# A change to a kernel

A Trainium2 kernel in raw Bass. Each change is traced through the code before it is run; then its result is given, and at the end why.

## The inputs

From the reference program:

~~~python
D_MODEL = 1024
BATCH = 1
SEQ = 256
DEPTH = 2
EPS = 1e-6
CHUNK = 128
RET_HEADS = 4
RET_DK = 256
RET_DV = 512
RET_QK = RET_HEADS * RET_DK
RET_V = RET_HEADS * RET_DV
ROPE_BASE = 10000.0
SSD_INNER = 2 * D_MODEL
SSD_HEADDIM = 64
SSD_HEADS = SSD_INNER // SSD_HEADDIM
SSD_GROUPS = 4
SSD_HPG = SSD_HEADS // SSD_GROUPS
SSD_STATE = 128
SSD_CONV = 4
SSD_BC = SSD_GROUPS * SSD_STATE
SSD_CONV_CH = SSD_INNER + 2 * SSD_BC
D_FF = -(-8 * D_MODEL // (3 * 256)) * 256
IN_SIZES = (RET_QK, RET_QK, RET_V, RET_V, SSD_INNER, SSD_CONV_CH, SSD_HEADS, D_MODEL, D_MODEL)
D_IN = sum(IN_SIZES)
GRID_W = 64
CTX_LEN = 256
N_HEADS = 8
Q_LORA = 256
KV_LORA = 128
QK_NOPE = 64
QK_ROPE = 32
V_HEAD = 64
ATT_WIDTH = N_HEADS * V_HEAD
ATT_SCALE = (QK_NOPE + QK_ROPE) ** -0.5
Q_BLOCK = 128
FOURIER_WIDTH = 256
POOL_WINDOWS = (2, 4, 8, 16)
POOL_GROUP = 64
POOL_WIDTH = POOL_GROUP * len(POOL_WINDOWS)
N_BRANCH = 3
PEER_HEADS = 8
N_KEYS = 128
N_EXPERTS = N_KEYS * N_KEYS
def setup_inputs(seed=0):
    out = dict(first_inputs(seed))
    for name, value in second_inputs(seed + 1).items():
        if name != "x":
            out[name + "_2"] = value
    return out
def setup_inputs(seed=0):
    import zlib
    import numpy as np
    out = dict(_drawn_inputs(seed))
    spreads = {}
    factors = {'d_skip': 4.579,
     'ssd_norm_w': 3.056,
     'ctx_2': 3.904,
     'b_mod_2': 3.782,
     'norm1_g_2': 6.611,
     'norm2_g_2': 35.968,
     'b_gate_2': 8.0,
     'q_norm_g_2': 8.0,
     'kv_norm_g_2': 8.0,
     'pool_scale_2': 8.0,
     'final_g_2': 8.335}
    for name, (base, spread) in spreads.items():
        noise = np.random.default_rng([zlib.crc32(name.encode()), seed]).standard_normal(out[name].shape)
        drawn = base * np.exp(spread * noise) if base else spread * noise
        out[name] = __import__('jax').numpy.asarray(drawn.astype(out[name].dtype))
    for name, factor in factors.items():
        out[name] = (out[name] * factor).astype(out[name].dtype)
    return out
~~~

## The kernel

This version passes the check below. Parts that the changes do not touch are left out, as marked.

~~~python
from contextlib import ExitStack
from itertools import chain, cycle
import concourse.bass as bass
from concourse import mybir
import numpy as np
P = 128
EPS = 1e-6
F32 = mybir.dt.float32
U32 = mybir.dt.uint32
ALU = mybir.AluOpType
ACT = mybir.ActivationFunctionType
AX = mybir.AxisListType
# ... lines 13 to 22 left out
def by2(ap):
    return ap.rearrange("p (a n) -> p a n", a=2)
class Arena:
    def __init__(self, base, start, size):
        self.base, self.start, self.size, self.at = base, start, size, 0
    def get(self, n, shape=None, parts=P):
        assert self.at + n <= self.size, (self.at, n, self.size)
        o = self.start + self.at
        self.at += n
        ap = self.base[0:parts, o:o + n]
        if shape is not None and len(shape) == 2:
            ap = ap.rearrange("p (a b) -> p a b", a=shape[0])
        elif shape is not None and len(shape) == 3:
            ap = ap.rearrange("p (a b c) -> p a b c", a=shape[0], b=shape[1])
        return ap
# ... lines 38 to 43 left out
        self.slot, self.ap, self.before = slot, slot.ap, slot.freed
# ... lines 45 to 48 left out
    def free(self, token):
        self.slot.freed = token
class Ring:
    def __init__(self, slots):
        self.slots, self.at = slots, 0
    def take(self):
        s = self.slots[self.at % len(self.slots)]
        self.at += 1
        return Turn(s)
# ... lines 58 to 60 left out
class Use:
    def __init__(self, bank, full=True):
        self.ap = bank.ap
        self.before = (bank.free_sem, bank.frees) if bank.frees else None
        bank.frees += 1
        self.free = (bank.free_sem, bank.frees)
        if full:
            bank.fulls += 1
            self.full = (bank.full_sem, bank.fulls)
class Banks:
    def __init__(self, banks):
        self.banks, self.at = banks, 0
    def take(self, full=True):
        b = self.banks[self.at % len(self.banks)]
        self.at += 1
        return Use(b, full)
class Rstd:
    def __init__(self, sm, n, at, mul, add, before, ss, var, done):
        self.sm, self.n, self.at, self.mul, self.add = sm, n, at, mul, add
        self.before, self.ss, self.var, self.done = before, ss, var, done
PACES = (0.8, 1.8, 1.5, 0.85, 0.46, 0.76)
A_SIZE = 27648
BIG_N = 53208
SIDE = 8300
class Plan:
    def __init__(self, nc, t, out, ctx):
        self.nc, self.t, self.out, self.ctx = nc, t, out, ctx
        self.items, self.sems, self.counts = [], {}, {}
        self.mods = nc.dram_tensor("mods", [2, 2, 6, 1024], F32, kind="Internal").ap()
        self.big = ctx.enter_context(nc.sbuf_tensor("big", [P, BIG_N], F32))
        aps = [ctx.enter_context(nc.psum_tensor(f"bank{i}", [P, 512], F32))[:, :] for i in range(8)]
        self.bank = [Bank(a, self.sem(f"full{i}"), self.sem(f"free{i}")) for i, a in enumerate(aps)]
        whole = Arena(self.big, 0, BIG_N)
# ... lines 94 to 99 left out
        self.rows = whole.get(192, (2, 96))
        self.mcols = whole.get(192, (4, 48))
        self.gcols = whole.get(64, (8, 8))
        self.X = whole.get(2048, (2, 1024))
# ... lines 104 to 127 left out
    def tick(self, name, by=1):
        self.counts[name] = self.counts.get(name, 0) + by
        return (self.sem(name), self.counts[name])
    def put(self, kind, **args):
        self.items.append((kind, args))
    def load(self, ring, src, n):
        w = ring.take()
        w.dst, w.src = w.ap[:, 0:n], src
        return w
    def rstd_of(self, sm, at, mul, add):
        key = "a" if sm is self.small else "b"
        r = Rstd(sm, 1, at, mul, add, self.stat_end.get(key), self.tick("squares_done"), self.tick("var_done"),
                 self.tick("rstd_done"))
        self.stat_end[key] = r.var
        return r
    def rstd(self, sm, n, mul, add, apart=False):
        key = "a" if sm is self.small else "b"
        before, rs = self.stat_end.get(key), []
        for at in range(n if apart else 1):
# ... lines 147 to 150 left out
    def order(self):
        t = self.t
        rings = [Banks(self.bank[i:i + 2]) for i in (0, 2, 4, 6)]
        self.pa, self.py, self.pa2, self.pb = rings
        self.px, self.ps = Banks(self.bank[0:6]), Banks(self.bank[6:8])
        self.put("consts")
        ar = Arena(self.big, self.A0, BIG_N - self.A0)
        self.wx = [Slot(ar.get(2048), self.sem(f"wx{i}")) for i in range(5)]
# ... lines 159 to 188 left out
                yield step
    def x_stream(self, ar):
        yield from self.first_block()
        yield "alone"
# ... lines 193 to 198 stand in the diff
                                   [side.get(2048) for _ in range(3 if l else 4)], side if l else None)
    def context_stream(self):
        ar = Arena(self.big, self.B0, BIG_N - self.B0)
        few = [Slot(ar.get(2048), self.sem(f"wb{i}")) for i in range(2)]
        mark = ar.at
        yield from self.modulation(self.pb, few, ar)
        ar.at = mark
# ... lines 206 to 210 left out
    def context_keys(self):
        ar = Arena(self.big, BIG_N - SIDE, SIDE)
        hT = ar.get(2048, (8, 256))
        mark = ar.at
        h = ar.get(2048, (2, 1024))
        hT_ok = yield from self.modulate(self.ps, self.smallb, self.C, 1, 1, 0, h, hT, self.side_ok)
        ar.at = mark
        self.ctx_kv_ok = yield from self.apart_keys_values(self.ps, Ring(self.wx), self.smallb, ar, 1, hT, hT_ok,
                                                           self.KC, self.VC)
    def first_block(self):
        put, tick, t = self.put, self.tick, self.t
        sm, X = self.small, self.X
        ar = Arena(self.big, self.A0, A_SIZE)
        hT = ar.get(2048, (8, 256))
        wr = Ring([Slot(ar.get(2048), self.sem(f"wa{i}")) for i in range(3)])
        mem = [ar.get(2048) for _ in range(2)]
        tok1, tok2 = [Ring([Slot(by2(m[:, 1024 * i:1024 * i + 1024])) for i in range(2)]) for m in mem]
        wt = [Slot(m, self.sem(f"wt{i}")) for i, m in enumerate(mem)]
        area = ar.get(6144, (24, 256))
        qk, YT = area[:, 16:24, :], area[:, 0:16, :]
        MT = ar.get(2048, (8, 256))
# ... lines 232 to 240 left out
        early, late = [m.rearrange("p a b -> p (a b)")[:, 0:2048].rearrange("p (t d) -> p t d", t=2) for m in (area, MT)]
        self.x_ok = self.x_ok0 = tick("d_x", 16)
        def stats(tt, hn):
            r = self.rstd_of(sm, tt, 1.0 / 1024, EPS)
            put("row_stats", src=X[:, tt, :], dump=hn[:, tt, :], r=r, ready=self.x_ok if tt else self.x_ok0)
            return r
        def scaled(tt, hn, r):
            done = tick("rows_scaled")
            put("row_scale", src=X[:, tt, :], dst=hn[:, tt, :], by=sm[:, 8 + tt:9 + tt], r=r, done=done)
            return done
# ... lines 251 to 258 left out
        for tt in range(2):
            hT_ok = turn(tt, early, None if tt else rs[0], hs[tt], self.col[0, "nmix"])
            yield 1.5
        for l in range(2):
# ... lines 263 to 272 left out
            def begin(kind, w, u, ready=None):
                put(kind, ws=[w], w=w, u=u, hT=hT, ready=ready)
# ... lines 275 to 531 left out
            def mix_out(tt, b):
                u, two = wide.take(), ws[2 * b:2 * b + 2]
                put("mix_out", ws=[] if tt else two, two=two, u=u, MT=MT, tt=tt, ready=None if tt + b else self.mt_ok,
                    X=X[:, tt, 512 * b:512 * b + 512])
# ... lines 536 to 604 left out
        self.x_ok0 = full_rows(0, r0)
        self.first_r = stats(0, late)
        put("ffn_add", us=us[2:4], X=X[:, 1, :])
        self.x_ok = us[3].free
        self.x_ok = full_rows(1, stats(1, late))
        yield 10
    def modulation(self, banks, few, ar):
        put, tick, t = self.put, self.tick, self.t
        c2, c3 = ar.get(16), ar.get(16)
        bm = Ring([Slot(ar.get(512), self.sem(f"d_bm{i}")) for i in range(2)])
        wr = Ring([Slot(ap, self.sem(f"wm{i}")) for i, ap in enumerate([w.ap for w in few] + [ar.get(2048) for _ in range(5)])])
# ... lines 616 to 662 left out
        self.c_ok, self.b_free = u.free, [u.free]
        put("mods_stored", ready=self.mods_ok)
    def mix_phase(self, banks, wr, sm, ar, l, X, vec, rope_on):
        hT = ar.get(2048, (8, 256))
# ... lines 667 to 671 left out
        mark = ar.at
        h = ar.get(2048, (2, 1024))
        hT_ok = yield from self.modulate(banks, sm, X, l, vec, 0, h, hT)
        ar.at = mark
        yield from self.mixer(banks, wr, sm, ar, l, hT, hT_ok, X, vec, rope_on, cs)
    c_ok = first_r = None
    def modulate(self, banks, sm, X, l, vec, which, h, hT, room=None):
        put, tick = self.put, self.tick
        r0, self.first_r = (None, self.first_r) if vec else (self.first_r, None)
        rs = [r0 or self.rstd_of(sm, 0, 1.0 / 1024, EPS), self.rstd_of(sm, 1, 1.0 / 1024, EPS)]
        ready = self.c_ok if vec else self.x_ok
        for tt in range(1 if r0 else 0, 2):
            put("row_stats", src=X[:, tt, :], dump=h[:, tt, :], r=rs[tt], ready=ready, room=room)
        yield 3
        done = [tick("rows_scaled"), tick("rows_scaled_v")]
# ... lines 687 to 689 left out
        gain, shift = self.gcols[:, 4 * l + 2 * vec + which // 3, :], self.mcols[:, 2 * l + vec, 8 * which:8 * which + 8]
        for tt in range(2):
# ... lines 692 to 702 left out
        put, tick, t = self.put, self.tick, self.t
        gb, sc, sh = memory
# ... lines 705 to 709 left out
        full = (self.sem(lane), self.counts[lane])
        def rows(turned):
            put("mod_gain", gb=gb, sc=sc, loaded=full)
            yield 1.3
            for tt in range(2):
                done = tick("mod_rows")
                put("mod_row", h=h[:, tt, :], gain=sc, sh=sh, ready=turned, done=done)
                yield 2.5
            return done
# ... lines 719 to 722 left out
        args = dict(wt=wt, hT=hT, ready=ready, n=n, u=u, tmp=tmp, r=r, scaled=[self.tick("lowrank_rows"), u.free])
# ... lines 724 to 730 left out
        parts = [banks.take() for _ in range(2)]
        args = dict(n=n, tmp=tmp, dst=dst, gcols=gcols, parts=parts, scaled=scaled)
# ... lines 733 to 735 left out
        put, tick, t = self.put, self.tick, self.t
# ... lines 737 to 765 left out
        put, tick, t = self.put, self.tick, self.t
# ... lines 767 to 786 left out
        for at in range(0, 6, 2):
# ... lines 788 to 797 left out
    def mixer(self, banks, wr, sm, ar, l, hT, hT_ok, X, vec, rope_on, cs):
        put, tick, t = self.put, self.tick, self.t
# ... lines 800 to 804 left out
        early = rope_on
# ... lines 806 to 815 left out
        mark = ar.at
# ... lines 817 to 850 left out
        Q = ar.get(2048, (8, 256), parts=96)
# ... lines 852 to 860 left out
        got = {}
# ... lines 862 to 870 left out
        turned = low["parts"][1].free
# ... lines 872 to 916 left out
        if wide:
            yield from self.beside(fill, 11, attend(), 18)
        else:
            yield from attend()
        if not wide or l == 0:
            ar.at = mark
        if not wide:
            if not early:
# ... lines 925 to 933 stand in the diff
            for b in range(3):
                if wide:
                    sgs.append(got["gate", c, b])
                else:
                    sgs.append(gate(b, c, Turn(sg_slots[b])))
# ... lines 939 to 943 left out
            mixed = tick("mixed")
            put("mix", ws=[w], us=us, srcs=((attT, 0, 4), (fT, 4, 2), (pyT, 6, 2)), sgs=sgs, ty=ty,
                MT=MT[:, 2 * c:2 * c + 2, :], done=mixed, ready=[got["aT"], got["f_ok"], got["py_ok"]] if c == 0 else [])
# ... lines 947 to 952 stand in the diff
            done = tick("token_mixed")
# ... lines 954 to 963 stand in the diff
        ar = kept or ar
        SC1 = ar.get(2048, (8, 256))
        rk = dict(cand=ar.get(256, (16, 16)), oh=ar.get(512, (32, 16)), sv=ar.get(32, (2, 16)), si=ar.get(32, (2, 16)),
                  sf=ar.get(32, (2, 16)), tp=ar.get(16).bitcast(U32), ab=ar.get(32, (2, 16)), ia=ar.get(32, (2, 16)),
                  iot=iot, iot_ok=iot_ok, l=l)
        ix_ok, gates_ok, ended = [[None] * 8 for _ in range(2)], {}, {}
        def rank(tt, h, sc, sc_ok, held=None):
            for p in range(2):
                put("rank_keys", src=sc[:, p, :], vals=rk["sv"][:, p, :], idx=rk["si"].bitcast(U32)[:, p, :],
                    ready=sc_ok if p == 0 else None)
                yield 1.8
            put("rank_pairs", tv=tvs[tt][:, h, :], rk=rk)
            yield 2.6
            ix_ok[tt][h] = tick("index_done")
            put("rank_index", rk=rk, dst=[e[:, tt, 16 * h:16 * h + 16] for e in eix], done=ix_ok[tt][h])
            if held:
                held.free(ix_ok[tt][h])
            yield 4.2
        def gates(tt, g):
# ... lines 983 to 990 left out
        scores = []
        asked = []
        def query(i, w=None):
            ws = [] if w else [self.load(wr, t["wpq"][l, i], 2048)]
            w, u, qt = w or ws[0], b2.take(), qts.take()
            w.free(u.full)
            put("peer_q", ws=ws, w=w, u=u, hT=hT, ready=hT_ok if i == 0 else None)
            asked.append((u, qt))
            ended["hT"] = u.full
        def score(i):
            u, qt = asked[i]
            v, sc = b2.take(), SC0.take()
            qt.free(v.full)
# ... lines 1004 to 1018 stand in the diff
            first = ranks(tiles=(0,))
            for i in range(9):
                if i < 8:
                    query(i)
                    yield 7
                    score(i)
# ... lines 1025 to 1031 stand in the diff
        h2 = ar.get(2048, (2, 1024))
        act, gat = ar.get(256, (2, 128)), ar.get(256, (2, 128))
        eix = [ar.get(256, (2, 128)).bitcast(U32) for _ in range(indices)]
        iot = ar.get(16)
        gl = ar.get(128 if vec else 32)
        iot_ok = tick("d_iota_c" if vec else "d_iota_x", 16)
        put("load_iota_c" if vec else "load_iota", dst=iot, done=iot_ok, before=[ready])
        mark = ar.at
        hT = ar.get(2048, (8, 256))
        keys = ar.get(2048, (16, 128))
        keys_ok = tick("d_keys_c" if vec else "d_keys_x", 16)
        put("load_keys_c" if vec else "load_keys", dst=keys, src=t["keys"][l], done=keys_ok, before=[ready])
        hT_ok = yield from self.modulate(banks, sm, X, l, vec, 3, h2, hT)
        return ar, mark, h2, act, gat, eix, gl, hT, hT_ok, keys, dict(keys=keys, keys_ok=keys_ok, iot=iot, iot_ok=iot_ok)
    def peer_c(self, banks, wr, sm, start, size, gslots, l, X):
        put, tick, t = self.put, self.tick, self.t
        got = yield from self.peer_queries(banks, sm, start, size, l, X, 1, self.c_ok, 2)
        ar, mark, h2, act, gat, eix, gl, hT, hT_ok, keys, rest = got
        m3 = ar.at
        kept = Arena(self.big, start + size - 3248, 3248)
        rows = self.modulated_rows(l, 1, 3, "norm2", h2, [ar.get(1024) for _ in range(3)], self.b_free)
        rows_ok = yield from rows(hT_ok)
        ar.at = m3
# ... lines 1055 to 1061 stand in the diff
        m5, m5_ok = wr.slots[wr.at % 2], tick("d_m5_c", 16)
        put("load_row", dst=m5.ap[:, 0:1024], src=self.mods[l, 1, 5:6, :].to_broadcast([P, 1024]), done=m5_ok, before=[m5.freed])
        assert ar.at <= size - 3248
        ar.at = mark
        free = []
# ... lines 1067 to 1070 left out
        second = ranks(tiles=(1,))
# ... lines 1072 to 1076 left out
        for n, (kind, tt, k) in enumerate(steps):
# ... lines 1078 to 1106 left out
            yield 1.5
        end = tick("peer_added")
        put("peer_add", m5=m5.ap[:, 0:1024], loaded=m5_ok, acc=h2, X=X, done=end)
        self.c_ok, self.b_free = end, [end]
# ... lines 1111 to 1147 stand in the diff
            put("load_row", dst=fw, src=t["fnorm"][1].to_broadcast([P, 1024]), done=fw_ok, before=[self.x_ok])
        by_pe = [[Use(banks.banks[2 * tt + i]) for i in range(2)] for tt in range(2)]
        pairs, free = [], []
        def more(ap, freed=None):
            s = Slot(ap, self.sem(f"pair{len(pairs)}"))
            s.count, s.freed = self.pair_counts.get(len(pairs), 0), freed
            pairs.append(s)
# ... lines 1155 to 1162 stand in the diff
            more(w.ap, w.freed)
            lent.append((w, pairs[-1]))
        lend(self.wx[3])
        lend(self.wx[4])
        for ap in places[-2:]:
            more(ap, rows_ok)
# ... lines 1169 to 1186 left out
        def rows_up(tt, rows, args):
            ok = tick("act_done")
# ... lines 1189 to 1212 left out
        at = 0
        for n, (tt, k) in enumerate(steps):
# ... lines 1215 to 1257 left out
def group(pe, o, pairs):
    n = len(pairs)
    for i, (a, b) in enumerate(pairs):
        last = pe.matmul(o, a, b, start=(i == 0), stop=(i == n - 1))
    return last
def tokens_first(pe, u, wt, hT, n=256, tiles=(0, 1)):
    o = by2(u.ap[:, 0:2 * n])
    for tt in tiles:
        last = group(pe, o[:, tt, :], [(hT[:, k, tt * P:tt * P + P], wt[:, k, 0:n]) for k in range(hT.shape[1])])
    return last
def channels_first(pe, u, wt, hT, blocks=(0, 1)):
    o = by2(u.ap)
    for i in blocks:
        last = group(pe, o[:, i, :], [(wt[:, k, i * P:i * P + P], hT[:, k, :]) for k in range(hT.shape[1])])
    return last
def turned(u, n):
    return u.ap[:, 0:n * P].rearrange("p (n t) -> p n t", n=n)
def tensor_program(pe, p):
    ident, umask, ones = p.ident, p.umask, p.ones
    def opened(u):
        if u.before:
            pe.wait_ge(*u.before)
    def k8(w):
        return w.dst.rearrange("p (k n) -> p k n", k=8)
# ... lines 1282 to 1290 left out
        for _ in range(n):
            pe.matmul(u.ap[:, 0:256], ident, p.masks, start=True, stop=True)
    def row_turn(src, us, ready, r=None, **_):
# ... lines 1294 to 1306 left out
        tokens_first(pe, u, k8(ws[0]), hT, n=32).then_inc(u.full[0], 1)
# ... lines 1308 to 1333 left out
        tokens_first(pe, u, k8(w), hT, tiles=(0,))
    def tokens_ended(w, u, hT):
        tokens_first(pe, u, k8(w), hT, tiles=(1,)).then_inc(u.full[0], 1)
# ... lines 1337 to 1342 left out
        for tt, u in enumerate(us):
# ... lines 1344 to 1355 left out
        for h, d, ok, y in ys:
# ... lines 1357 to 1397 left out
        wk = w.dst.rearrange("p (k n) -> p k n", k=16)
        opened(u)
        for ok in ready:
# ... lines 1401 to 1405 left out
        wk = w.dst.rearrange("p (k n) -> p k n", k=16)
        for ok in ready:
# ... lines 1408 to 1425 left out
        wk = by2(w.dst)
# ... lines 1427 to 1440 left out
        for i, (w, done) in enumerate(zip(three, dones)):
# ... lines 1442 to 1469 left out
    def col_turn(h, us, done, r=None, **_):
# ... lines 1471 to 1481 left out
        for ok in ready or ():
            pe.wait_ge(*ok)
        pe.wait_ge(*ws[0].full)
        tokens_first(pe, u, wt, hT, n=n).then_inc(u.full[0], 1)
    def low_turn(n, tmp, parts, scaled, **_):
        for tt, v in enumerate(parts):
# ... lines 1488 to 1509 left out
        for tt, u in enumerate(vu):
# ... lines 1511 to 1525 left out
    def att_score(q, pairs, h, u, ready, **_):
        opened(u)
        for ok in ready:
            pe.wait_ge(*ok)
# ... lines 1530 to 1545 left out
    def fourier(ws, u, ua, uf, hT, zfT, AB, **_):
# ... lines 1547 to 1551 left out
        for tt, v in enumerate(ua):
            opened(v)
            group(pe, v.ap, [(zfT[:, k, tt * P:tt * P + P], FC[:, k, :]) for k in range(2)]).then_inc(v.full[0], 1)
# ... lines 1555 to 1580 left out
    def token_gate(ws, u, hT, **_):
        channel_chunk(u, ws[0], hT)
    def mix(ws, us, srcs, ready, **_):
        wk = k8(ws[0])
        for ok in ready:
            pe.wait_ge(*ok)
        pe.wait_ge(*ws[0].full)
        for u, (src, k0, n) in zip(us, srcs):
            o = by2(u.ap)
            opened(u)
            for m in range(2):
                last = group(pe, o[:, m, :], [(wk[:, k0 + k, m * P:m * P + P], src[:, k, :]) for k in range(n)])
            last.then_inc(u.full[0], 1)
    def token_out(ws, u, MT, ready, **_):
# ... lines 1595 to 1600 stand in the diff
        channel_chunk(u, w, hT)
    def peer_scores(u, qt, keys, i, ready, keys_ok, **_):
        o = by2(u.ap)
        opened(u)
        if keys_ok:
            pe.wait_ge(*keys_ok)
        pe.wait_ge(*ready)
        for tt in range(2):
# ... lines 1609 to 1612 left out
    def up_pe(row, full, d, diag, us, k, done, **_):
# ... lines 1614 to 1623 left out
    kinds = dict(consts=consts, row_turn=row_turn, dt=dt, dt_sums=dt_sums, channels_begun=channels_begun,
                 tokens_begun=tokens_begun, branch_begun=branch_begun, conv_in=conv_in, gate_in=gate_in,
                 xs_turn=xs_turn, group_mask=group_mask, heads=heads, heads_end=heads_end, group_turn=group_turn,
                 v_in=v_in, rope_in=rope_in, scores=scores, score_v=score_v, head_turn=group_turn,
                 branch_gate=branch_gate, branch_out=branch_out, mix_out=mix_out, ffn_in=ffn_in, ffn_begun=ffn_begun, ffn_second=ffn_second,
# ... lines 1629 to 1635 stand in the diff
def vector_program(v, p):
    step_sem = p.sem("vector_step")
    steps = [0]
    def step(inst):
# ... lines 1640 to 1664 left out
    def row_stats(r, **_):
# ... lines 1666 to 1726 left out
        v.scalar_tensor_tensor(conv["dst"], h, 1.0, c, ALU.add, ALU.mult).then_inc(conv["done"][0], 1)
# ... lines 1728 to 1732 left out
        v.scalar_tensor_tensor(gate["dst"], gate["h"].ap, 1.0, by2(u.ap), ALU.add, ALU.mult).then_inc(u.free[0], 1)
# ... lines 1734 to 1755 left out
        for tt in range(2):
# ... lines 1757 to 1790 left out
        for tt, u in enumerate(yp):
# ... lines 1792 to 1798 left out
        to = c.ap[:, 0:256] if c else MT
# ... lines 1800 to 1842 left out
        for ok in ready:
# ... lines 1844 to 1855 left out
        src = turned(u, 4).rearrange("p b (j r) -> p r j b", j=4)[:, 0:2]
# ... lines 1857 to 1868 left out
    def row_scale_v(src, dst, by, r, done):
        v.wait_ge(*r.done)
        v.tensor_scalar(dst, src, by, None, ALU.mult).then_inc(done[0], 1)
    def col_turn_out(us, dst, gain, shift, cols_ok, **_):
        u = us[1]
        v.wait_ge(*cols_ok)
# ... lines 1875 to 1880 left out
    def low_turn_out(n, dst, gcols, parts, **_):
        for tt, u in enumerate(parts):
            v.wait_ge(*u.full)
            v.tensor_tensor(dst[:, :, tt * P:tt * P + P], turned(u, n // P), bc(gcols, P), ALU.mult).then_inc(u.free[0], 1)
# ... lines 1885 to 1903 left out
    def q_up(Q, u2, cs, rt, done, **_):
# ... lines 1905 to 1908 left out
    def load_cs(done, **_):
        v.wait_ge(*done)
    def att_score(nk, u, sm, c, rc, peak, before, **_):
# ... lines 1912 to 1919 left out
    def fourier(ua, AB, **_):
# ... lines 1921 to 1928 left out
    def mix(us, sgs, ty, MT, done, **_):
        for b, (u, (s, s_ok)) in enumerate(zip(us, sgs)):
# ... lines 1931 to 1933 left out
            v.scalar_tensor_tensor(ty if b else MT, s.ap, 1.0, by2(u.ap), ALU.add, ALU.mult).then_inc(u.free[0], 1)
# ... lines 1935 to 1937 left out
            if b == 2:
                v.tensor_tensor(MT, MT, ty, ALU.add).then_inc(done[0], 1)
                v.wait_ge(*done)
    def token_out(u, ty, m2, m2_ok, X, done, **_):
        if m2_ok:
            v.wait_ge(*m2_ok)
        v.wait_ge(*u.full)
        v.scalar_tensor_tensor(ty, by2(u.ap), 0.5, bcm(m2, 2), ALU.mult, ALU.mult).then_inc(u.free[0], 1)
# ... lines 1946 to 1951 stand in the diff
        step(v.max_index(idx[:, 0:8], vals[:, 0:8], src))
        settled()
        step(v.match_replace(src, vals[:, 0:8], src, -3.0e38))
# ... lines 1955 to 1969 left out
    def rank_index(rk, dst, done):
        ab, ia, oh, sf, iot = rk["ab"], rk["ia"], rk["oh"], rk["sf"], rk["iot"]
# ... lines 1972 to 1979 left out
        v.wait_ge(*rk["iot_ok"])
# ... lines 1981 to 2001 left out
    def gates(g3, tv, low, **_):
# ... lines 2003 to 2015 left out
    def gelu(at, u, ag, gat, cubed, **_):
# ... lines 2017 to 2034 left out
    def gelu_all_end(at, u, gat, tanh, done):
# ... lines 2036 to 2038 left out
        v.tensor_tensor(at, u, gat, ALU.mult).then_inc(done[0], 1)
# ... lines 2040 to 2044 left out
    def up(s, by, at, first, ready, chain, done):
        v.wait_ge(*ready)
        v.wait_ge(*s.full)
        if first:
            v.wait_ge(p.sem("rows_read"), rows_read[0])
            v.tensor_scalar(at, s.ap, by, None, ALU.mult).then_inc(done[0], 1)
        else:
            v.wait_ge(*chain)
            v.scalar_tensor_tensor(at, s.ap, by, at, ALU.mult, ALU.add).then_inc(done[0], 1)
# ... lines 2054 to 2076 left out
    def final(X, by, fw, r, loaded, normed, **_):
        v.wait_ge(*loaded)
        v.wait_ge(*r.done)
        v.scalar_tensor_tensor(X, X, by, fw, ALU.mult, ALU.mult).then_inc(normed[0], 1)
    kinds = dict(consts=consts, block_consts=block_consts, row_stats=row_stats, row_turn=row_turn, dt=dt, dt_sums=dt_sums,
                 conv_in=conv_in, conv_end=conv_end, gate_in=gate_in, group_mask=group_mask, heads=heads, group_gate=group_gate, group_stats=group_stats,
                 group_turn=group_turn, rope_in=rope_in, scores=scores, score_v=score_v, head_gate=head_gate,
# ... lines 2084 to 2090 stand in the diff
    for kind, args in p.items:
        if kind in kinds:
            kinds[kind](**args)
def scalar_program(s, p):
# ... lines 2095 to 2105 left out
    def row_stats(src, dump, r, ready, room=None):
        for ok in (ready, room):
            if ok:
                s.wait_ge(*ok)
        squares(r, [src], [dump])
    def row_scale(src, dst, by, r, done, ready=None):
# ... lines 2112 to 2115 left out
        s.activation(dst, src, ACT.Copy, scale=by).then_inc(done[0], 1)
# ... lines 2117 to 2141 left out
    def xs_turn(us, dst, before, **_):
        if before:
            s.wait_ge(*before)
        for u, d in zip(us, dst):
            s.wait_ge(*u.full)
            s.copy(d, turned(u, 2)).then_inc(u.free[0], 1)
# ... lines 2148 to 2181 left out
    def branch_gate(u, s=None, **_):
# ... lines 2183 to 2186 left out
        e.activation(sc.ap, by2(u.ap), ACT.Tanh, scale=0.5).then_inc(u.free[0], 1)
# ... lines 2188 to 2197 left out
    def col_turn_out(us, dst, gain, shift, cols_ok, **_):
        u = us[0]
        s.wait_ge(*cols_ok)
# ... lines 2201 to 2207 left out
    def low_rank_scale(n, u, tmp, r, scaled, **_):
# ... lines 2209 to 2211 left out
        for tt in range(2):
            s.activation(tmp[:, tt, :], o[:, tt, :], ACT.Copy, scale=r.sm[:, 8 + tt:9 + tt]).then_inc(scaled[tt][0], 1)
    def key_rope_out(u, K, **_):
        s.wait_ge(*u.full)
        s.copy(K[64:96, :, :], bcm(u.ap[64:96, 0:256], 8)).then_inc(u.free[0], 1)
    def key_roped(K, rt, turned, done, **_):
        s.wait_ge(*turned)
        s.copy(K[64:96, :, :], bcm(rt[64:96, 0, :], 8)).then_inc(done[0], 1)
    def kv_up(K, ku, at, **_):
        for j, u in enumerate(ku, at):
            s.wait_ge(*u.full)
            s.copy(K[0:64, 2 * j:2 * j + 2, :], by2(u.ap[0:64, :])).then_inc(u.free[0], 1)
    def q_up(Q, u, **_):
        s.wait_ge(*u.full)
        s.copy(Q, by2(u.ap[0:96, :])).then_inc(u.free[0], 1)
# ... lines 2227 to 2230 left out
    def att_turn(dst, u, **_):
        s.wait_ge(*u.full)
        s.copy(dst, turned(u, 4)).then_inc(u.free[0], 1)
    def att_turnp(nk, u, pt, **_):
# ... lines 2235 to 2237 left out
        s.copy(pt.ap[:, 0:nk, :], turned(u, nk)).then_inc(u.free[0], 1)
    def att_score(nk, u, p, sm, c, peak, **_):
# ... lines 2240 to 2244 left out
    def fourier(u, uf, zfT, fT, **_):
        s.wait_ge(*u.full)
        s.copy(zfT, by2(u.ap)).then_inc(u.free[0], 1)
        s.wait_ge(*uf.full)
        s.copy(fT, by2(uf.ap)).then_inc(uf.free[0], 1)
    def pool(u, zp, **_):
        s.wait_ge(*u.full)
        s.copy(zp, by2(u.ap)).then_inc(u.free[0], 1)
    def token_gate(u, bias, s=None, **_):
        sc = s
        if sc.before:
            e.wait_ge(*sc.before)
        e.wait_ge(*u.full)
        for m in range(2):
            last = e.activation(sc.ap[:, m, :], by2(u.ap)[:, m, :], ACT.Tanh, scale=0.5, bias=bias[m])
        last.then_inc(u.free[0], 1)
    def peer_q_out(u, qt, **_):
        if qt.before:
# ... lines 2263 to 2268 stand in the diff
        s.wait_ge(*u.full)
        s.copy(sc.ap.rearrange("p a b -> p (a b)"), u.ap[:, 0:256])
        s.copy(SC1[:, i, :], u.ap[:, 256:512]).then_inc(u.free[0], 1)
    def gates(g3, low, exp, **_):
        s.wait_ge(*low)
        s.activation(g3, g3, ACT.Exp).then_inc(exp[0], 1)
    def gelu(u, cubed, tanh, **_):
# ... lines 2276 to 2280 left out
    def up_pe(d, by, ready, diag, **_):
# ... lines 2282 to 2284 left out
        s.activation(d.ap, p.ident, ACT.Copy, scale=by).then_inc(diag[0], 1)
    e = s
    kinds = dict(consts=consts, row_stats=row_stats, row_scale=row_scale, dt=dt, conv_in=conv_in, conv_end=conv_end, gate_in=gate_in,
                 xs_turn=xs_turn, heads=heads, group_stats=group_stats, v_in=v_in, score_v=score_v, head_turn=head_turn,
# ... lines 2289 to 2295 stand in the diff
            kinds[kind](**args)
def gpsimd_program(g, p):
    def consts():
# ... lines 2299 to 2314 left out
    def mod_load(gb, sc, sh, srcs, loaded, before):
        for ok in before:
            g.wait_ge(*ok)
        for dst, src in zip((gb, sh, sc), srcs):
            g.dma_start(dst, src).then_inc(loaded[0], 16)
    def load_iota(dst, done, before):
        g.wait_ge(*before[0])
        g.dma_start(dst, p.t["iota16"]).then_inc(done[0], 16)
    def load_keys(dst, src, done, before):
# ... lines 2324 to 2331 left out
def sync_program(q, p):
# ... lines 2333 to 2355 left out
    def mods_stored(ready):
        for ok in ready:
            q.wait_ge(*ok)
    def mod_load(gb, sc, sh, srcs, loaded, before):
        for ok in before:
            q.wait_ge(*ok)
# ... lines 2362 to 2442 left out
def chunks(w, n=256):
    L, K, N = w.shape
# ... lines 2445 to 2524 left out
~~~

## The check

Each version is built for the chip and then run in the instruction-level simulator with its race detector on. The run must end, and the outputs must be finite and agree with the reference within bounds. A version can fail by a data race, a semaphore race, a deadlock, NaN or inf, wrong values, a read of memory that it has not written, or a refusal by the build. The simulator fills memory that was never written with NaN and refuses most reads of bytes that still belong to an earlier tile. The race detector takes semaphore waits and drains, with what follows from them, as order. Queue order serves between TensorE's matmuls and transposes, except in the row-tile case below; on another engine it does not order a compute instruction's write after an earlier compute instruction's read, whatever the distance. It also counts as data races, when nothing orders them, two engines on one PSUM bank and 32-partition quadrant, reads included; two matmuls from different row tiles of one tiling mode into one bank and quadrant; and two Pool instructions in which different Q7 cores both read or both write the same 16 partitions, the cores being counted from each operand's start partition. A wait on an engine's compute instruction covers its earlier compute instructions. Most reads of SBUF or PSUM bytes last written under another tensor's name are refused, padding included.

## Change 1, to the kernel above

~~~diff
--- before.py
+++ after.py
@@ -193,6 +193,7 @@
         for l in range(2):
             ar.at = self.xmark
             yield from self.mix_phase(self.px, Ring(self.wx), self.small, ar, l, self.X, 0, True)
+            self.wx = self.wx[4:] + self.wx[:4]
             side = Arena(self.big, BIG_N - SIDE, SIDE)
             yield from self.peer_x(self.px, self.small, self.A0 + self.xmark, BIG_N - self.A0 - self.xmark - SIDE, l,
                                    self.X, iter(()) if l else self.context_keys(),
@@ -925,9 +926,11 @@
                 zfT, AB, fT, zp, poT, pyT = mixed_buffers()
                 yield from spectral()
             sg_slots = [Slot(ar.get(512, (2, 256))) for _ in range(3)]
-        ty = ar.get(512, (2, 256))
-        MT = ar.get(2048, (8, 256))
-        m2 = ar.get(1024)
+        room = ar
+        if not vec:
+            room = Arena(self.big, BIG_N - SIDE, SIDE)
+            room.at = 4096
+        MT, m2, ty = room.get(2048, (8, 256)), room.get(1024), room.get(512, (2, 256))
         mixed = None
         for c in range(4):
             sgs = []
@@ -947,6 +950,10 @@
             yield
         m2_ok = tick("d_m2_c" if vec else "d_m2_x", 16)
         put("load_row", dst=m2, src=self.mods[l, vec, 2:3, :].to_broadcast([P, 1024]), done=m2_ok, before=[got["aT"]])
+        if not vec:
+            assert wr.at % 5 == 0 and wr.slots == self.wx, wr.at
+            self.mixed, self.tile_out = mixed, self.tiles_out(banks, wr, l, X, MT, m2, m2_ok, ty, mixed)
+            return
         for i in range(4):
             w, u = self.load(wr, t["wout"][l, i], 2048), banks.take()
             w.free(u.full)
@@ -954,10 +961,25 @@
             put("token_out", ws=[w], u=u, MT=MT, ready=None if i else mixed, ty=ty, m2=m2[:, 256 * i:256 * i + 256],
                 m2_ok=None if i else m2_ok, X=X[:, :, 256 * i:256 * i + 256], done=done)
             yield
-        if vec:
-            self.c_ok, self.b_free = done, [done]
-        else:
-            self.x_ok = done
+        self.c_ok, self.b_free = done, [done]
+    def tiles_out(self, banks, wr, l, X, MT, m2, m2_ok, ty, mixed):
+        put = self.put
+        ws = [self.load(wr, self.t["wout"][l, i], 2048) for i in range(4)]
+        put("prefetch", ws=ws)
+        def begin(tt, b):
+            u = Use(banks.banks[2 * tt + b])
+            two = ws[2 * b:2 * b + 2]
+            put("tile_begun", w=two[0], u=u, MT=MT, tt=tt, ready=None if tt + b else mixed)
+            def end():
+                done = self.tick("token_mixed")
+                put("tile_out", w=two[1], u=u, MT=MT, tt=tt, ty=ty.rearrange("p a b -> p (a b)"), m2=m2[:, 512 * b:512 * b + 512],
+                    m2_ok=None if tt + b else m2_ok, X=X[:, tt, 512 * b:512 * b + 512], done=done)
+                if tt:
+                    for w in two:
+                        w.free(u.full)
+                return done
+            return end
+        return begin
     def routing(self, ar, b2, wr, sm, l, vec, hT, hT_ok, keys, keys_ok, iot, iot_ok, tvs, gat, eix, qts, GH, kept=None):
         put, tick, t = self.put, self.tick, self.t
         SC0 = Ring([Slot(ar.get(256, (2, 128))) for _ in range(3 if GH == 8 else 8)])
@@ -1004,15 +1026,34 @@
             put("peer_q_out", u=u, qt=qt)
             put("peer_scores", u=v, qt=qt, keys=keys, i=i, ready=u.free, keys_ok=keys_ok if i == 0 else None)
             put("peer_scores_out", u=v, i=i, sc=sc, SC1=SC1)
-            scores.append((sc, v.free))
+            scores.append((sc, [v.free, v.free]))
             ended["keys"] = v.full
+        def query_tile(tt, w, keys_ok):
+            u, qt = b2.take(), qts.take()
+            if not tt:
+                asked.append(None)
+            put("peer_q_tile", w=w, u=u, hT=hT[:, :, tt * P:tt * P + P], ready=hT_ok[tt])
+            if tt:
+                w.free(u.full)
+            def score_tile():
+                v, sc = b2.take(), scores[0][0] if tt else SC0.take()
+                qt.free(v.full)
+                put("peer_q_tile_out", u=u, qt=qt)
+                put("peer_scores_tile", u=v, qt=qt, keys=keys, ready=u.free, keys_ok=None if tt else keys_ok)
+                put("peer_scores_tile_out", u=v, before=None if tt else sc.before,
+                    dst=SC1[:, 0, :] if tt else sc.ap.rearrange("p a b -> p (a b)"))
+                if tt:
+                    scores[0][1].append(v.free)
+                else:
+                    scores.append((sc, [v.free]))
+            return score_tile
         def ranks(asking=None, tiles=(0, 1)):
             for tt in tiles:
                 for h in range(8):
                     while asking and len(scores) <= h:
                         next(asking)
                     sc, ok = scores[h]
-                    yield from rank(tt, h, by2(SC1[:, h, :]) if tt else sc.ap, ok, None if tt else sc)
+                    yield from rank(tt, h, by2(SC1[:, h, :]) if tt else sc.ap, ok[tt], None if tt else sc)
                     if (h + 1) % GH == 0:
                         yield from gates(tt, h // GH)
         def route():
@@ -1025,7 +1066,7 @@
                 for _ in range(4 if i else 0):
                     yield next(first)
             yield from first
-        return route, query, score, ranks, ix_ok, gates_ok, ended
+        return route, query, score, ranks, ix_ok, gates_ok, ended, query_tile
     def peer_queries(self, banks, sm, start, size, l, X, vec, ready, indices):
         put, tick, t = self.put, self.tick, self.t
         ar = Arena(self.big, start, size)
@@ -1055,7 +1096,7 @@
         qts = Ring([Slot(ar.get(512, (2, 256)))])
         qts.slots[0].freed = rows_ok
         tvs = [kept.get(128, (8, 16)) for _ in range(2)]
-        route, _, _, ranks, ix_ok, gates_ok, _ = self.routing(ar, banks, wr, sm, l, 1, hT, hT_ok, tvs=tvs, gat=gat, eix=eix,
+        route, _, _, ranks, ix_ok, gates_ok, _, _ = self.routing(ar, banks, wr, sm, l, 1, hT, hT_ok, tvs=tvs, gat=gat, eix=eix,
                                                               qts=qts, GH=8, kept=kept, **rest)
         yield from route()
         yield "pace", PACES[3]
@@ -1111,37 +1152,84 @@
     def peer_x(self, banks, sm, start, size, l, X, side, spare, last):
         put, tick, t = self.put, self.tick, self.t
         wr = Ring(self.wx[:3])
-        early = [self.load(wr, t["wpq"][l, i], 2048) for i in range(3)]
-        put("prefetch", ws=early)
-        got = yield from self.peer_queries(banks, sm, start, size, l, X, 0, self.x_ok, 1)
-        ar, mark, h2, act, gat, eix, gl, hT, hT_ok, keys, rest = got
-        eix = eix[0]
+        early = [self.load(wr, t["wpq"][l, 0], 2048)]
+        put("prefetch", ws=early[0:1])
+        ar = Arena(self.big, start, size)
+        h2 = ar.get(2048, (2, 1024))
+        act, gat, eix = ar.get(256, (2, 128)), ar.get(256, (2, 128)), ar.get(256, (2, 128)).bitcast(U32)
+        iot, gl = ar.get(16), ar.get(32)
+        hT = ar.get(2048, (8, 256))
+        keys = ar.get(2048, (16, 128))
+        iot_ok, keys_ok = tick("d_iota_x", 16), tick("d_keys_x", 16)
+        put("load_keys", dst=keys, src=t["keys"][l], done=keys_ok, before=[self.mixed])
+        put("load_iota", dst=iot, done=iot_ok, before=[self.mixed])
         ag = ar.get(32)
         both = ar.get(1024)
         qts = Ring([Slot(both[:, 512 * i:512 * i + 512].rearrange("p (a n) -> p a n", a=2)) for i in range(2)])
         tvs = [ar.get(128, (8, 16)) for _ in range(2)]
-        parts = self.routing(ar, Banks(banks.banks[4:6]), wr, sm, l, 0, hT, hT_ok, tvs=tvs, gat=gat, eix=[eix], qts=qts, GH=1, **rest)
-        _, query, score, ranks, ix_ok, gates_ok, ended = parts
+        hT_ok = []
+        parts = self.routing(ar, Banks(banks.banks[4:6]), wr, sm, l, 0, hT, hT_ok, keys=keys, keys_ok=None, iot=iot, iot_ok=iot_ok,
+                             tvs=tvs, gat=gat, eix=[eix], qts=qts, GH=1)
+        _, query, score, ranks, ix_ok, gates_ok, ended, query_tile = parts
         yield "alone"
         dgs = Ring([Slot(ar.get(128)) for _ in range(5)])
         places = [ar.get(2048) for _ in range((ar.size - ar.at) // 2048)]
+        gain, shift = self.gcols[:, 4 * l + 1, :], self.mcols[:, 2 * l, 24:32]
+        def stats(tt, ready):
+            r = self.rstd_of(sm, tt, 1.0 / 1024, EPS)
+            put("row_stats", src=X[:, tt, :], dump=h2[:, tt, :], r=r, ready=ready)
+            return r
+        def scaled(tt, r, ready):
+            done = tick("rows_scaled")
+            put("row_scale", src=X[:, tt, :], dst=h2[:, tt, :], by=sm[:, 8 + tt:9 + tt], r=r, done=done, ready=ready)
+            us = [Use(banks.banks[i]) for i in range(2)]
+            return dict(h=h2[:, tt, :], us=us, dst=hT[:, :, tt * P:(tt + 1) * P], done=done, gain=gain, shift=shift,
+                        cols_ok=self.cols_ok)
+        def turned(args):
+            put("col_turn_out", **args)
+            hT_ok.append([u.free for u in args["us"]])
+        begin = self.tile_out
+        begin(0, 0)()
+        x_ok0 = begin(0, 1)()
+        r0 = stats(0, x_ok0)
+        begin(1, 0)()
+        first = scaled(0, r0, x_ok0)
+        put("col_turn", **first)
+        turned(first)
+        end = begin(1, 1)
+        score_tile = query_tile(0, early[0], keys_ok)
+        self.x_ok = end()
+        score_tile()
+        early += [self.load(wr, t["wpq"][l, i], 2048) for i in (1, 2)]
+        put("prefetch", ws=early[1:])
         rows = self.modulated_rows(l, 0, 3, "norm2", h2, [places[-2][:, 0:1024], places[-2][:, 1024:2048], places[-1][:, 0:1024]],
                                    [self.x_ok])
         def ask():
-            for i in range(8):
+            score_tile = query_tile(1, early[0], None)
+            yield
+            score_tile()
+            yield
+            for i in range(1, 8):
                 query(i, early[i] if i < 3 else None)
                 yield
                 score(i)
                 yield
         asking = ask()
         route = ranks(asking)
-        for _ in range(3):
+        next(route)
+        second = scaled(1, stats(1, self.x_ok), self.x_ok)
+        next(route)
+        put("col_turn", **second)
+        next(route)
+        turned(second)
+        next(route)
+        for _ in range(2):
             next(asking)
-        for _ in range(6):
+        for _ in range(2):
             next(route)
-        for _ in range(7):
+        for _ in range(8):
             next(asking)
-        rows_ok = yield from rows(hT_ok)
+        rows_ok = yield from rows(hT_ok[0] + hT_ok[1])
         m5, m5_ok = both, tick("d_m5_x", 16)
         if last:
             fw, fw_ok, dump = last.get(1024), tick("d_final", 16), last.get(1024)
@@ -1155,8 +1243,8 @@
             free.append(s)
         for ap in places[:-2]:
             more(ap)
-        for ap in spare:
-            more(ap)
+        for i, ap in enumerate(spare):
+            more(ap, self.x_ok if i > 1 else None)
         brief = [] if last else pairs[-len(spare):]
         lent = []
         def lend(w):
@@ -1595,6 +1683,34 @@
         if ready:
             pe.wait_ge(*ready)
         token_chunk(u, ws[0], MT)
+    def tile_begun(w, u, MT, tt, ready, **_):
+        opened(u)
+        if ready:
+            pe.wait_ge(*ready)
+        pe.wait_ge(*w.full)
+        wk = k8(w)
+        group(pe, u.ap[:, 0:256], [(MT[:, k, tt * P:tt * P + P], wk[:, k, :]) for k in range(8)])
+    def tile_out(w, u, MT, tt, **_):
+        pe.wait_ge(*w.full)
+        wk = k8(w)
+        group(pe, u.ap[:, 256:512], [(MT[:, k, tt * P:tt * P + P], wk[:, k, :]) for k in range(8)]).then_inc(u.full[0], 1)
+    def peer_q_tile(w, u, hT, ready):
+        opened(u)
+        for ok in ready:
+            pe.wait_ge(*ok)
+        pe.wait_ge(*w.full)
+        wk = k8(w)
+        for i in range(2):
+            last = group(pe, u.ap[:, i * P:i * P + P], [(wk[:, k, i * P:i * P + P], hT[:, k, :]) for k in range(8)])
+        last.then_inc(u.full[0], 1)
+    def peer_scores_tile(u, qt, keys, ready, keys_ok):
+        opened(u)
+        if keys_ok:
+            pe.wait_ge(*keys_ok)
+        pe.wait_ge(*ready)
+        for m in range(2):
+            last = pe.matmul(u.ap[:, m * P:m * P + P], qt.ap[:, m, 0:P], keys[:, m, :], start=True, stop=True)
+        last.then_inc(u.full[0], 1)
     def peer_q(w, u, hT, ready, **_):
         for ok in ready or ():
             pe.wait_ge(*ok)
@@ -1629,7 +1745,8 @@
                  ffn_out=ffn_out, ffn_last=ffn_last, mod=mod,
                  mod_columns=mod_columns, col_turn=col_turn, low_rank=low_rank, low_turn=low_turn, key_rope=key_rope, key_roped=key_roped,
                  kv_up=kv_up, kv_up_made=kv_up, q_up=q_up, att_score=att_score, att_turnp=att_turnp, att_out=att_out, att_turn=att_turn, fourier=fourier, pool=pool,
-                 token_gate=token_gate, mix=mix, token_out=token_out, peer_q=peer_q, peer_scores=peer_scores, up_pe=up_pe)
+                 token_gate=token_gate, mix=mix, token_out=token_out, tile_begun=tile_begun, tile_out=tile_out, peer_q=peer_q,
+                 peer_q_tile=peer_q_tile, peer_scores=peer_scores, peer_scores_tile=peer_scores_tile, up_pe=up_pe)
     for kind, args in p.items:
         if kind in kinds:
             kinds[kind](**args)
@@ -1946,6 +2063,14 @@
         v.wait_ge(*u.free)
         v.tensor_tensor(X, X, ty, ALU.add).then_inc(done[0], 1)
         v.wait_ge(*done)
+    def tile_out(u, ty, m2, m2_ok, X, done, **_):
+        if m2_ok:
+            v.wait_ge(*m2_ok)
+        v.wait_ge(*u.full)
+        v.scalar_tensor_tensor(ty, u.ap, 0.5, m2, ALU.mult, ALU.mult).then_inc(u.free[0], 1)
+        v.wait_ge(*u.free)
+        v.tensor_tensor(X, X, ty, ALU.add).then_inc(done[0], 1)
+        v.wait_ge(*done)
     def best(src, vals, idx):
         step(v.max(vals[:, 0:8], src))
         settled()
@@ -2084,7 +2209,7 @@
                  branch_out=branch_out, mix_out=mix_out, ffn_in=ffn_in, ffn_add=ffn_add, full_norm=full_norm, mod_c=mod_c,
                  context_in=context_in, mod_add=mod_add, mod_gain=mod_gain, mod_row=mod_row, mod_zero=mod_zero,
                  mod_columns=mod_columns, row_scale_v=row_scale_v, col_turn_out=col_turn_out, low_rank_mid=low_rank_mid, low_turn_out=low_turn_out, key_roped=key_roped, kv_up=kv_up, kv_up_out=kv_up,
-                 q_up=q_up, load_cs=load_cs, att_score=att_score, fourier=fourier, pool=pool, mix=mix, token_out=token_out,
+                 q_up=q_up, load_cs=load_cs, att_score=att_score, fourier=fourier, pool=pool, mix=mix, token_out=token_out, tile_out=tile_out,
                  rank_keys=rank_keys, rank_pairs=rank_pairs, rank_index=rank_index, gates=gates, gates_end=gates_end,
                  gelu=gelu, gelu_end=gelu_end, gelu_all=gelu_all, gelu_all_end=gelu_all_end, down=down, up=up,
                  peer_part=peer_part, peer_add=peer_add, final=final)
@@ -2263,6 +2388,16 @@
             s.wait_ge(*qt.before)
         s.wait_ge(*u.full)
         s.copy(qt.ap, by2(u.ap) if len(qt.ap.shape) == 3 else u.ap).then_inc(u.free[0], 1)
+    def peer_q_tile_out(u, qt):
+        if qt.before:
+            s.wait_ge(*qt.before)
+        s.wait_ge(*u.full)
+        s.copy(qt.ap[:, :, 0:P], by2(u.ap[:, 0:256])).then_inc(u.free[0], 1)
+    def peer_scores_tile_out(u, before, dst):
+        if before:
+            s.wait_ge(*before)
+        s.wait_ge(*u.full)
+        s.copy(dst, u.ap[:, 0:256]).then_inc(u.free[0], 1)
     def peer_scores_out(u, i, sc, SC1, **_):
         if sc.before:
             s.wait_ge(*sc.before)
@@ -2289,7 +2424,8 @@
                  branch_gate=branch_gate, ffn_in=ffn_in, mod_c=mod_c, context_in=context_in, col_turn_out=col_turn_out,
                  low_rank_out=low_rank_out, low_rank_scale=low_rank_scale, key_rope_out=key_rope_out, key_roped=key_roped, kv_up=kv_up, kv_up_out=kv_up, q_up=q_up,
                  att_out=att_out, att_turn=att_turn, att_turnp=att_turnp, att_score=att_score, fourier=fourier, pool=pool,
-                 token_gate=token_gate, peer_q_out=peer_q_out, peer_scores_out=peer_scores_out, gates=gates, gelu=gelu,
+                 token_gate=token_gate, peer_q_out=peer_q_out, peer_scores_out=peer_scores_out, peer_q_tile_out=peer_q_tile_out,
+                 peer_scores_tile_out=peer_scores_tile_out, gates=gates, gelu=gelu,
                  gelu_all=gelu_all, up_pe=up_pe)
     for kind, args in p.items:
         if kind in kinds:
~~~

### Trace

1. Hunks in order.
- `x_stream`: `self.wx` is rotated by four after each `mix_phase`.
- `mixer`: for x, `MT`, `m2`, `ty` move to the side arena from offset 4096; the order of the three changes.
- `mixer` end: x returns early with `self.mixed` and `self.tile_out`; the context path keeps its loop.
- `tiles_out`: four `wout` slots, banks 0..3, half-row groups.
- `routing`: scores hold a token per tile; `query_tile`/`score_tile` for head 0.
- `peer_c`: one more value to unpack.
- `peer_x`: the arena is laid out inline, per-tile norm, turn and query; spare pairs from index 2 gain a wait.
- PE, DVE and ACT: five new kinds and the tables.

2. Weight slots. `tiles_out` has no `yield`, so its four loads happen inside `mixer`, on the old ring. With `wr.at % 5 == 0` they take w0..w3, leaving w4 next. The rotation then gives [w4, w0, w1, w2, w3], and `Ring(self.wx[:3])` is w4, w0, w1. `early[0]` takes w4, last used by the mixer. Are w0 and w1 freed before `early` 1 and 2 take them? `begin(1, 0)()` runs `w.free(u.full)` for w0 and w1, and the takes stand after `end()`. `lend(self.wx[3])` and `[4]` are w2 and w3, freed by tile (1,1), also earlier. Layer 1 starts from the rotated list. The assertion depends on load counts in omitted lines; nothing printed contradicts it.

3. Side memory. 4096+2048+1024+512 = 7680, under 8300. For l=0 the spares sit at 0, 2048, 4096, 6144: indices 2 and 3 overlap `MT`, `m2`, `ty`. `more(ap, self.x_ok if i > 1 else None)` waits for the final X add, which follows PE's `MT` reads (`u.full`) and DVE's reads of `m2` and `ty`. For l=1 spare 2 is `MT`; `fw` is 6144..7168, the old `m2`, loaded `before=[self.x_ok]`; `dump` covers `ty` and is used at the end. Closed.

4. What lived in the side arena before `MT` is written? In l=1 it was pairs and then `context_keys`; l=1 attention reads `KC`/`VC`, which those keys fill, and `mix` follows the attention through `got["aT"]`. The `m2` load waits on the same token. In l=0 it was the context stream, whose arena reaches BIG_N. `yield "alone"` stands right after `first_block`, before the mixer; the merging code is left out, so that this drains the context cannot be confirmed. If it does, waits on later PE, ACT and DVE instructions cover their earlier ones. Left as a residual risk, as is the mixer arena's own upper reach.

5. Early loads. `load_keys` and `load_iota` now wait on `self.mixed` rather than `x_ok`. Does anything in the mixer's arena outlive `mixed`? The last `mixed` increment is on DVE after `us[2].full`, so PE has read `attT`, `fT`, `pyT` and the gates' `hT`; DVE has read the sigmoids. `MT`, `m2`, `ty` are no longer there. This is exactly what the move to the side buys. Closed.

6. Tile products. Tile (0,0): bank 0, `tile_begun` writes columns 0..255, `tile_out` 256..511, each a complete start/stop group. By the Trainium skill's PSUM page the second start clears bits, not data, and the first group is finished. DVE waits `u.full`, writes `ty`, waits `u.free`, adds to X, waits `done`. The next `ty` write follows that wait. Shapes: 512 columns of u, `m2` and X agree. Each DVE op has one PSUM input. `tile_begun` has no increment; `tile_out` behind it on PE covers it.

7. Engine orders, as a deadlock test. PE: tiles (0,0), (0,1), (1,0), `col_turn` 0, begun (1,1), `peer_q_tile` 0, out (1,1), scores. ACT: `row_stats` 0 on `x_ok0`, `row_scale` 0, `col_turn_out`, `peer_q_tile_out`. DVE: tile adds 0, the variance, tile (1,0), `col_turn_out`, tile (1,1). Each wait points to an item earlier in the list: `peer_q_tile` needs `hT_ok[0]`, made by `col_turn_out`, which needs `col_turn`. Sync holds `prefetch` of slots w0 and w1 until tile (1,0), whose weights were loaded by the first prefetch. No cycle.

8. Banks 0 and 1. `col_turn` 0 takes `Use` after tiles (0,0), (0,1); `col_turn` 1 takes it after `col_turn` 0; frees come from ACT for `us[0]` and DVE for `us[1]`, one each. Ranking takes no PSUM between the second `Use` and its `put`. Banks 4 and 5 alternate: u, v for tile 0, u, v for tile 1, then heads 1..7. Each has one full and one free.

9. Head 0 indexing. `asked.append(None)` occurs once, so `asked[1]` is head 1. `scores[0]` is appended in tile 0 and given its second token in tile 1; rank reads `ok[tt]`, and tile-1 ranks come much later. For tile 0 the slot is `sc`; tile 1 goes to `SC1[:, 0, :]`, the same 256 columns that `by2` reads. `qt.ap[:, m, 0:P]` is written from `by2(u.ap[:, 0:256])`: block m, 128 tokens. `keys[:, m, :]` as head 0's halves fits (16,128), though the old indexing line is omitted.

10. Waits lost with `peer_queries`. Heads 1..7 pass `ready=None` and `keys_ok=None`. PE has already waited `hT_ok[1]` in `query_tile(1)` and `keys_ok` in `score_tile` 0, on the same engine. `qts` has two slots: head 1 reuses slot 0 after its `v.full`. `SC0` has eight slots for eight heads. Slot w4 is freed by `query_tile(1)` before head 3 takes it.

11. Generator counts. First `next(route)`: `rank_keys` p0; second: p1; third: pairs; `turned(second)` fills `hT_ok[1]`; fourth: index. Only then does `ask` index `hT_ok[1]`. `ask` yields 2+14 = 16 times; the explicit calls before `rows` are 2+8, and `ranks` may draw a few, so no early end there.

12. Does an earlier index let a gather land too soon? Index 0 of tile 0 now follows only `x_ok0`. `places[:-2]` are old mixer bytes, released by `mixed`, which precedes it. The last two places wait `rows_ok`; lent slots wait their `freed`. `rows(hT_ok[0] + hT_ok[1])` gives `mod_row` all four tokens, so `h2` is overwritten only after both turns.

13. Norm. `row_stats` 1 is put after `x_ok`; `scaled` follows at once and ACT waits on GpSimd's rstd, put with it. Ticks are made in put order. `row_scale` receives a single token as `ready`; the lines using it are omitted, and `ready=None` in its signature fits one. Gain index 4l+1 and shift 24:32 equal those of `modulate` with `which=3`.

14. Weighing. No fault follows from the printed lines. The riskiest new accesses are the gathers into spares 2 and 3 over `MT`, `m2` and `ty`, closed by `more(ap, self.x_ok if i > 1 else None)`. The remaining doubt is a race with context buffers in the side arena at l=0. The forecast is a pass.

Verdict before the run: it passes the check (chance of passing: 77 in 100).

### Result

The version passed the check. It also gave the right result on a Trainium2 chip.

## Why change 1 passed

A near version failed with a data race:

~~~text
RaceCondition: Single-core race (core 0)
WRITE(big) without proper synchronization with prior op WRITE(big) that updates wx0 to 112, but this WRITE only waited on wx0 >= 96. Both are SDMA packets (numbered per (queue, engine) ring, over the whole run, in the order their producers registered them): prior is packets on HWDGE queue of SP (qSPDynamicHW) engines 0,1,2,3,4,5,6,7,8,9,10,11,12,13,14,15 (#324 on engine 0); current is packets on HWDGE queue of SP (qSPDynamicHW) engines 0,1,2,3,4,5,6,7,8,9,10,11,12,13,14,15 (#328 on engine 0): same ring (engine 0), but no packet from #324 up to (not including) #328 carries DMB or WB, and a bit  [cut]
[cut]
~~~

From that version to this one:

~~~diff
--- before.py
+++ after.py
@@ -1154,5 +1154,5 @@
         wr = Ring(self.wx[:3])
         early = [self.load(wr, t["wpq"][l, 0], 2048)]
-        put("prefetch", ws=early)
+        put("prefetch", ws=early[0:1])
         ar = Arena(self.big, start, size)
         h2 = ar.get(2048, (2, 1024))
~~~

The fragile place is a Python list. `put` only stores its arguments (`self.items.append((kind, args))`); the engine programs replay them once the whole plan is made. `peer_x` later runs `early += [self.load(wr, t["wpq"][l, i], 2048) for i in (1, 2)]`, which extends the same list in place.

The passing line, `put("prefetch", ws=early[0:1])`, stores a separate one-element list. So the first prefetch carries one load and `put("prefetch", ws=early[1:])` carries the other two.

The near version stored `early` itself. On replay its first prefetch held three loads, and the second issued two of them again. The message fits: a DMA write into `big` that takes `wx0` to 112 is followed by another, on the same SP queue, ordered only after `wx0 >= 96`. In 16s, that is the seventh completion against the sixth. The likely pair is one load and its repeat, though the message does not name them, and the `prefetch` body is left out.

The deciding rules are Python's in-place `+=`, from the code, and the Trainium skill's DMA page: two DMAs on one queue are not ordered without a wait on the first one's completion semaphore.

The trace in hindsight. The forecast was right, but no step examined the aliased list. Steps 2 and 7 came nearest, checking when slots w0 and w1 are free, without asking which list object the first `prefetch` holds; the slice was passed over.

Step 6 is false in "Each DVE op has one PSUM input": `scalar_tensor_tensor` reads one PSUM operand, `u.ap`, while the add of `X` and `ty` reads none. Step 1 miscounts in "five new kinds": the diff adds six, `tile_begun`, `tile_out`, `peer_q_tile`, `peer_scores_tile`, `peer_q_tile_out` and `peer_scores_tile_out`. Step 12 is false, harmlessly, that index 0 of tile 0 "now follows only `x_ok0`": `rank_index` runs on DVE behind `tile_out` of tile (1,1), whose `v.wait_ge(*done)` waits for `x_ok`.

The result settles step 4's open doubt about context buffers in the side arena, as far as the simulator's race detector sees, and step 2's about the assertion. Steps 2, 4, 5 and 13 rested partly on left-out lines.

To carry over. When a kernel plan records arguments for later replay, check whether a recorded list is extended in place afterwards: here `early += ...` after `put("prefetch", ws=early)` would issue two loads twice, and the slice prevents it.
